# A change to a kernel

A Trainium2 kernel in raw Bass. Each change is traced through the code before it is run; then its result is given, and at the end why.

## The inputs

From the reference program:

~~~python
D_MODEL = 1024
BATCH = 1
SEQ = 256
DEPTH = 2
N_MIXERS = 2
N_GDN_LAYERS = (DEPTH + 1) // 2
N_SB_LAYERS = DEPTH // 2
GDN_HEAD_DIM = 128
GDN_QK_HEADS = D_MODEL // 128
GDN_V_HEADS = 2 * GDN_QK_HEADS
GDN_KEY_DIM = GDN_QK_HEADS * GDN_HEAD_DIM
GDN_VAL_DIM = GDN_V_HEADS * GDN_HEAD_DIM
GDN_CONV_K = 4
GDN_CONV_DIM = 2 * GDN_KEY_DIM + GDN_VAL_DIM
GDN_IN_DIM = GDN_CONV_DIM + GDN_VAL_DIM + 2 * GDN_V_HEADS
GDN_CHUNK = 64
SB_HEAD_DIM = 128
SB_HEADS = D_MODEL // SB_HEAD_DIM
SB_DIM = SB_HEADS * SB_HEAD_DIM
SB_BLOCK = 128
FF_DIM = 7 * D_MODEL // 2
N_EXPERTS = 8
TOP_K = 2
DEEPNORM_ALPHA = (2.0 * DEPTH) ** 0.25
DEEPNORM_BETA = (8.0 * DEPTH) ** -0.25
LN_EPS = 1e-5
RMS_EPS = 1e-6
kernel_name = 'hybrid_gdn_stickbreak_moe_deepnorm'
~~~

The reference program's inputs, by name, type and shape:

~~~text
x: float32 [1, 256, 1024]
gdn_w_in: float32 [1, 1024, 6176]
gdn_conv_w: float32 [1, 4, 4096]
gdn_a_log: float32 [1, 16]
gdn_dt_bias: float32 [1, 16]
gdn_norm_w: float32 [1, 128]
gdn_w_out: float32 [1, 2048, 1024]
sb_w_in: float32 [1, 1024, 3072]
sb_w_out: float32 [1, 1024, 1024]
ffn_w_gate: float32 [1, 1024, 3584]
ffn_w_up: float32 [1, 1024, 3584]
ffn_w_down: float32 [1, 3584, 1024]
moe_router: float32 [1, 1024, 8]
moe_w_gate: float32 [1, 8, 1024, 3584]
moe_w_up: float32 [1, 8, 1024, 3584]
moe_w_down: float32 [1, 8, 3584, 1024]
ln_g: float32 [2, 2, 1024]
ln_b: float32 [2, 2, 1024]
~~~

## The kernel

This version passes the check below. Parts that the changes do not touch are left out, as marked.

~~~python
from contextlib import ExitStack
import concourse.bass as bass
from concourse import mybir
ALU = mybir.AluOpType
ACT = mybir.ActivationFunctionType
AX_X = mybir.AxisListType.X
F32 = mybir.dt.float32
F32R = mybir.dt.float32r
I32 = mybir.dt.int32
ds = bass.ds
P = 128
SEQ = 256
NT = SEQ // P
D = 1024
# ... lines 15 to 24 left out
FF = 3584
FC = FF // 512
NE = 8
TOPK = 2
SBH = 8
HALF = 64
# ... lines 31 to 33 left out
TURNS = BODIES + MAX_OVER + 1
PAIR = HALF + P
ZERO_ROW = TURNS * PAIR
META_ROWS = 13 * P
LIGHT_IDS, HEAVY_IDS, COUNT, NEXT = 0, TURNS, TURNS, 2 * TURNS
# ... lines 39 to 42 left out
RAW = 6
# ... lines 44 to 50 left out
FFN_UNITS = 6 * FC
SBIN_UNITS = 12
SBOUT_UNITS = 4
# ... lines 54 to 56 left out
U_SBOUT = U_SBIN + SBIN_UNITS
U_MOE = U_SBOUT + SBOUT_UNITS
# ... lines 59 to 62 left out
ZS = [c for c, (kind, _) in enumerate(CHUNKS) if kind == "z"]
PASSES = [(0, 0), (1, 0), (0, 1), (1, 1)]
SUB = 32
SB_BANK = [0, 4, 2, 6]
MIX_BANK = [4, 5, 2, 3]
SB_CHUNKS = [(2, 0), (0, 0), (1, 0), (0, 1), (1, 1), (2, 1)]
WIDE_CHUNKS = 3
# ... lines 70 to 75 stand in the diff
SMALL = 16 * 4
class Stages:
    def __init__(self, sem, names, lead=False):
        self.sem = sem
        self.names = list(names)
        self.lead = len(self.names) if lead else 0
        assert len(set(self.names)) == len(self.names)
    def after(self, name, turn=0):
        return turn * len(self.names) + self.names.index(name) + 1 + self.lead
def hybrid_trunk(nc, x, gdn_w_in, gdn_conv_w, gdn_a_log, gdn_dt_bias, gdn_norm_w, gdn_w_out,
                 sb_w_in, sb_w_out, ffn_w_gate, ffn_w_up, ffn_w_down,
                 moe_router, moe_w_gate, moe_w_up, moe_w_down, ln_g, ln_b, out):
    with ExitStack() as ctx:
        def sb(name, shape, dt=F32, where=ctx):
            return where.enter_context(nc.sbuf_tensor(name, shape, dt))
        def sem(name):
            return ctx.enter_context(nc.semaphore(name))
        raw = sb("raw", [P, RAW, UNIT])
# ... lines 94 to 109 left out
        ps = ctx.enter_context(nc.psum_tensor("ps", [P, 8, 512], F32))
# ... lines 111 to 135 left out
        et = raw[:, GRAW:RAW, :].rearrange("p s (h d) -> p (s h) d", d=P)
# ... lines 137 to 181 left out
        fm = ExitStack()
# ... lines 183 to 213 left out
        before = sb("before", [P, NE, NE], F32, fm)
# ... lines 215 to 227 left out
        backi = sb("backi", [P, TOPK * NT], I32, fm)
        minus = sb("minus", [P, NT, 1], F32, fm)
        key, first_at, pos, heavy, row_at, cap, over_row = (sb(n, [P, NE], F32, fm) for n in
                                                            ("key", "first_at", "pos", "heavy", "row_at", "cap", "over_row"))
        next_light = sb("next_light", [P, TURNS], F32, fm)
        block_row = sb("block_row", [P, 2 * TURNS], F32, fm)
# ... lines 234 to 239 stand in the diff
        by_slot = nc.dram_tensor("by_slot", (ZERO_ROW + 1, D), F32, kind="Internal").ap()
        meta_by_slot = nc.dram_tensor("meta_by_slot", (META_ROWS, 2), F32, kind="Internal").ap()
        raw_in = [sem(f"raw_in{i}") for i in range(RAW)]
        hi_done = sem("hi_done")
        first_hi = sem("first_hi")
        first_in = [sem(f"first_in{k}") for k in range(4)]
        lo_done = sem("lo_done")
        unit_used = sem("unit_used")
# ... lines 248 to 260 left out
        S_dve = Stages(sem("S_dve"), ["bal", "cw", "baT", "ba", "xdt", "b1", "sp", "g", "neg", "kdc"])
# ... lines 262 to 306 left out
        R_dve = Stages(sem("R_dve"), ["rwl", "z", "fo", "bf", "ba", "bb", "bc", "nl", "lr", "hr", "lg", "above", "same", "first", "both", "place", "mask",
# ... lines 308 to 312 left out
        K_act = Stages(sem("K_act"), ["h0", "h1"])
# ... lines 314 to 316 left out
        def cols(w, half, c0):
            return w[half * 512:(half + 1) * 512, ds(c0, 512)].rearrange("(k p) n -> p k n", p=P)
# ... lines 319 to 332 left out
        def units(j, turn=0):
            return j + 6 * turn + 1 + CREDIT
        def raw_slot(j):
            return raw[:, (j - U_FFN + GRAW) % RAW if j >= U_FFN else j % GRAW, :]
        def raw_sem(j):
            return raw_in[(j - U_FFN) % RAW] if j >= U_FFN else gdn_in[j % GRAW]
        def raw_count(j, turn=0):
            return 16 * (turn + (j - U_FFN) // RAW + 1) if j >= U_FFN else 16 * (j // GRAW + (j % GRAW > 0))
        block = ctx.enter_context(nc.Block())
        @block.sync
        def _(sp):
            def load(j, turn, src, k):
                sp.wait_ge(lo_done, units(j - (RAW if j >= U_FFN else GRAW), turn))
                sp.dma_start(raw_slot(j).rearrange("p (k n) -> p k n", k=k), src).then_inc(raw_sem(j), 16)
            for t in range(NT):
                sp.dma_start(X[:, t], x[0, t * P:(t + 1) * P, :]).then_inc(x_in[t], 16)
            for k in range(4):
                sp.dma_start(raw_slot(0)[:, k * 512:k * 512 + 512], gdn_w_in[0, k * P:k * P + P, CHUNK_COL["k"]:CHUNK_COL["k"] + 512])\
                  .then_inc(first_in[k], 16)
            for c, (kind, i) in enumerate(CHUNKS):
                for half in range(2):
                    if 2 * c + half:
                        load(2 * c + half, 0, cols(gdn_w_in[0], half, CHUNK_COL[kind] + 512 * i), 4)
                    if 2 * c + half == 2:
                        sp.dma_start(baw, gdn_w_in[0, :, BA0:BA0 + 32].rearrange("(k p) n -> p k n", p=P)).then_inc(small_in, 16)
                        sp.dma_start(cwr, gdn_conv_w[0].rearrange("j (c p) -> (j c) p", p=P)).then_inc(small_in, 16)
                        sp.dma_start(dtb[:], gdn_dt_bias[0].partition_broadcast(P)).then_inc(small_in, 16)
                        sp.dma_start(negA[:], gdn_a_log[0].partition_broadcast(P)).then_inc(small_in, 16)
                if c == 6:
                    sp.wait_ge(cst_step, CST)
                    for r0 in range(0, ZERO_ROW + 1, P):
                        count = min(P, ZERO_ROW + 1 - r0)
                        sp.dma_start(by_slot[r0:r0 + count, :].rearrange("p (a n) -> p a n", n=256),
                                     zeros[0:count].bitcast(F32).unsqueeze(1).broadcast_to([count, 4, 256])).then_inc(zeroed, 16)
                    sp.dma_start(meta_by_slot.rearrange("(p r) c -> p (r c)", p=P),
# ... lines 368 to 370 left out
            sp.wait_ge(inverse_pe.sem, inverse_pe.after("w"))
            sp.wait_ge(diag_done, 4)
            sp.wait_ge(sqo_done, 2 * NG)
            for t in range(NT):
                sp.dma_start(X[:, t], x[0, t * P:(t + 1) * P, :]).then_inc(x_back, 16)
            sp.wait_ge(AV_done, NG)
            def chunk(base, turn, wg, wu, wd, c):
                for i, w in enumerate((wg, wu)):
                    for half in range(2):
                        load(base + 4 + 2 * i + half, turn + c, cols(w, half, (c + 1) * 512), 4)
                for half in range(2):
                    load(base + 8 + half, turn + c, rows(wd, c * 512 + half * 256), 2)
            def first_chunk(base, turn, wg, wu):
                for i, w in enumerate((wg, wu)):
                    for half in range(2):
                        load(base + 2 * i + half, turn, cols(w, half, 0), 4)
            def last_down(base, turn, wd):
                for half in range(2):
                    load(base + 4 + half, turn + FC - 1, rows(wd, (FC - 1) * 512 + half * 256), 2)
            def ffn(base, turn, wg, wu, wd):
                first_chunk(base, turn, wg, wu)
                with sp.Fori(0, FC - 1) as c:
                    chunk(base, turn, wg, wu, wd, c)
                last_down(base, turn, wd)
            ffn(U_FFN, 0, ffn_w_gate[0], ffn_w_up[0], ffn_w_down[0])
            for c, (part, i) in enumerate(SB_CHUNKS):
                for half in range(2):
                    load(U_SBIN + 2 * c + half, 0, cols(sb_w_in[0], half, part * D + 512 * i), 4)
# ... lines 399 to 402 left out
            wd_all = moe_w_down[0].rearrange("e k n -> (e k) n")
            def weights(e):
                return wg_all[ds(e * D, D), :], wu_all[ds(e * D, D), :], wd_all[ds(e * FF, FF), :]
            def slot_rows(r, at, count):
                if isinstance(r, int):
                    sp.wait_ge(K_pe.sem, K_pe.after("x1", r - 1))
# ... lines 409 to 449 stand in the diff
            sp.dma_start(out[0, 0:P, 512:D], X[:, 0, 512:D]).then_inc(out_done, 16)
            sp.wait_ge(ln_dve[3].sem, ln_dve[3].after("b10"))
            sp.dma_start(out[0, P:SEQ, 0:512], X[:, 1, 0:512]).then_inc(out_done, 16)
            sp.wait_ge(z_out, 2)
            sp.dma_start(out[0, P:SEQ, 768:D], X[:, 1, 768:D]).then_inc(out_done, 16)
            sp.wait_ge(ln_dve[3].sem, ln_dve[3].after("b11"))
            sp.dma_start(out[0, P:SEQ, 512:768], X[:, 1, 512:768]).then_inc(out_done, 16)
            sp.wait_ge(out_done, 16 * 5)
        @block.gpsimd
        def _(pool):
# ... lines 460 to 534 left out
            for k in range(TOPK):
                for t in range(NT):
                    at = bass.IndirectOffsetOnAxis(ap=sloti[:, k * NT + t:k * NT + t + 1], axis=0)
# ... lines 538 to 540 left out
            for k in range(TOPK):
                for t in range(NT):
                    at = bass.IndirectOffsetOnAxis(ap=sloti[:, k * NT + t:k * NT + t + 1], axis=0)
# ... lines 544 to 549 left out
            for h in range(2):
                nc.gpsimd.dma_start(light_meta[HALF * h:HALF * h + HALF], pairs[0:HALF]).then_inc(meta_in, 16)
# ... lines 552 to 560 left out
            for k in range(TOPK):
                for t in range(NT):
                    at = bass.IndirectOffsetOnAxis(ap=backi[:, k * NT + t:k * NT + t + 1], axis=0)
# ... lines 564 to 576 left out
        def _(act):
            act.sem_inc(hi_done, 1)
            for S in (dense, moe):
                act.sem_inc(S["s"], 1)
                act.sem_inc(S["hh"], 1)
            def hi(j, turn=0):
                act.wait_ge(raw_sem(j), raw_count(j, turn))
                first = isinstance(turn, int) and turn == 0
                if j < U_FFN:
                    act.wait_ge(unit_used, units(j - SPLIT))
                elif j < U_FFN + 6 and first:
                    if j == U_FFN:
                        act.wait_ge(w1_done, NG)
                    elif j == U_FFN + 1:
                        act.wait_ge(ot_done, 4)
                    elif j == U_FFN + 2:
                        act.wait_ge(ot_done, 8)
                    else:
                        act.wait_ge(unit_used, units(U_FFN - 1))
                elif j < U_SBIN + 2:
                    act.wait_ge(unit_used, units(j - DEEP, turn))
                elif j < U_SBIN + 5:
                    act.wait_ge(unit_used, units(U_SBIN - 2 if j == U_SBIN + 2 else U_SBIN - 1))
                elif j < U_MOE + SPLIT and first:
                    act.wait_ge(unit_used, units(j - SPLIT))
                elif j < U_MOE + DEEP and first:
                    act.wait_ge(mixed, SBH // 2)
                else:
                    act.wait_ge(unit_used, units(j - DEEP, turn))
                nc.scalar.activation(unit_hi(j), raw_slot(j), ACT.Copy).then_inc(hi_done, 1)
            def transposed(k, t, th, banks):
                for half in range(2):
                    act.wait_ge(xt_pe, 4 * k + 2 * t + half + 1)
                    nc.scalar.activation(th[:, 4 * half:4 * half + 4, t * P:(t + 1) * P],
                                         ps[:, banks[t] + half, :].rearrange("p (k s) -> p k s", s=P),
                                         ACT.Copy).then_inc(xt_hi, 1)
            def row_high(t, w):
                nc.scalar.activation(Xh[:, t, w], X[:, t, w], ACT.Copy).then_inc(xh_done, 1)
            def last_normalized(th, banks):
                nc.scalar.activation(warm[:, 2], rw[:, 0, 0:1], ACT.Sqrt, scale=0.0)
                for t in range(NT):
                    act.wait_ge(ln_dve[2].sem, ln_dve[2].after(f"ag{t}"))
                    nc.scalar.activation(sdev[:, t], mv[:, t, 1:2], ACT.Sqrt, bias=LN_EPS).then_inc(ln_act[2].sem, 1)
                    for half in range(2):
# ... lines 621 to 624 left out
                        nc.scalar.activation(th[:, 4 * half:4 * half + 4, t * P:(t + 1) * P],
                                             ps[:, banks[t] + half, :].rearrange("p (k s) -> p k s", s=P),
                                             ACT.Copy).then_inc(xt_hi, 1)
# ... lines 628 to 642 left out
            def first_tap(n):
# ... lines 644 to 648 left out
                act.wait_ge(unit_used, units(2 * c + 1))
# ... lines 650 to 668 left out
            def gate(i):
                c = ZS[i]
                act.wait_ge(unit_used, units(2 * c + 1))
# ... lines 672 to 675 left out
            def squares(done, count, bank, dst, t, h0, sem_, before):
                act.wait_ge(done, count)
# ... lines 678 to 695 left out
            nc.scalar.activation(bah[:], baw, ACT.Copy).then_inc(S_act.sem, 1)
# ... lines 697 to 736 left out
            nc.scalar.activation(rwh, rw[:], ACT.Copy).then_inc(R_act.sem, 1)
# ... lines 738 to 760 left out
            nc.scalar.activation(t11[bb, :, bb], t11[bb, :, 0:SUB], ACT.Copy).then_inc(t11_b, 1)
# ... lines 762 to 785 left out
            def w0_out(gr):
# ... lines 787 to 789 left out
                nc.scalar.activation(ab[:, gr % 2, 0], ps[:, 4 + gr, :], ACT.Copy).then_inc(w0s_done, 1)
            def state_out(gr):
                act.wait_ge(state_pe.sem, state_pe.after("S", gr))
                nc.scalar.activation(ab[:, gr % 2, 1], ps[:, 4 + gr, :], ACT.Copy).then_inc(Ss_done, 1)
# ... lines 794 to 800 left out
            def w1_out(gr):
                act.wait_ge(w1_done, gr + 1)
                nc.scalar.activation(ab[:, gr % 2, 1], ps[:, 4 + gr, :], ACT.Copy).then_inc(w1s_done, 1)
# ... lines 804 to 815 left out
            def out_hi(c):
                act.wait_ge(ot_done, c + 1)
                if c > 3:
                    act.wait_ge(unit_used, units(U_OUT + c - 4))
# ... lines 820 to 873 left out
            def silu(S, n, gate, hs, banks):
                act.wait_ge(unit_used, gate)
                act.wait_ge(S["t"], n + 1)
                nc.scalar.activation(hs[:], ps[:, banks, :], ACT.Silu).then_inc(S["s"], 1)
            def hidden(S, n, hTh, banks):
                act.wait_ge(S["t"], n + 2)
                nc.scalar.activation(hTh[:].rearrange("p t m d -> p t (m d)"), ps[:, banks, :], ACT.Copy).then_inc(S["hh"], 1)
# ... lines 881 to 909 left out
            def values(i):
                act.wait_ge(unit_used, units(U_SBIN + (11 if i else 1)))
                bank = 0 if i else 4
                nc.scalar.activation(vs[:, :, 512 * i:512 * i + 512], ps[:, bank:bank + 2, :], ACT.Copy).then_inc(v_copied, 1)
            def queries(i):
                act.wait_ge(unit_used, units(U_SBIN + (7 if i else 3)))
                bank = 6 if i else 0
                nc.scalar.activation(qTs[:, 4 * i:4 * i + 4, :].rearrange("p (b h) s -> p b (h s)", b=2), ps[:, bank:bank + 2, :],
                                     ACT.Copy, scale=SCALE).then_inc(q_copied, 1)
# ... lines 919 to 929 left out
            def mixed_high(p):
                act.wait_ge(mixed, p + 1)
                nc.scalar.activation(aTh[:, 2 * p:2 * p + 2, :].rearrange("p h s -> p (h s)"), ps[:, MIX_BANK[p], :], ACT.Copy)\
# ... lines 933 to 965 left out
            hi(U_MOE)
            nc.scalar.activation(counting[:, 0, :], LT, ACT.Copy).then_inc(R_act.sem, 1)
            nc.scalar.activation(counting[:, 1, :], ONES, ACT.Copy).then_inc(R_act.sem, 1)
# ... lines 969 to 971 left out
            for k in range(1, 4):
                hi(U_MOE + k)
            for half in range(2):
                act.wait_ge(K_pe.sem, K_pe.after(f"x{half}"))
                nc.scalar.activation(xeh[:, 4 * half:4 * half + 4, :].rearrange("p k s -> p (k s)"), ps[:, 4 + 2 * half, :],
                                     ACT.Copy).then_inc(K_act.sem, 1)
            for k in range(4, 6):
                hi(U_MOE + k)
            def heavy_rows(r):
                for half in range(2):
                    act.wait_ge(K_pe.sem, K_pe.after(f"x{half}", r))
                    nc.scalar.activation(xeh[:, 4 * half:4 * half + 4, :].rearrange("p k s -> p (k s)"), ps[:, 5 + 2 * half, :],
                                         ACT.Copy).then_inc(K_act.sem, 1)
# ... lines 985 to 991 stand in the diff
            def output_sent(r, meta, i, row, count):
                gates = meta[0:count, i, 0:1] if isinstance(i, int) else meta[0:count, ds(i, 1), 0:1].rearrange("p a b -> p (a b)")
                nc.scalar.activation(rows_io[0:count], ps[0:count, 2:4, :].rearrange("p b n -> p (b n)"), ACT.Copy,
                                     scale=gates).then_inc(yh_done, 1)
                act.wait_ge(yh_done, r + 1)
                act.dma_start(by_slot[ds(row, count), :], rows_io[0:count]).then_inc(y_sent, 16)
            def heavy_sent(h, r):
                act.wait_ge(unit_used, units(U_MOE + DOWN[3] + 1, FC * r))
                output_sent(r, heavy_meta, h, h * PAIR + HALF, P)
            def light_copied(r):
                act.wait_ge(unit_used, units(U_MOE + DOWN[3] + 1, FC * r))
                nc.scalar.activation(hs[:, D:2 * D], ps[:, 2:4, :].rearrange("p b n -> p (b n)"), ACT.Copy).then_inc(y_copied, 1)
            def light_sent(l, r):
                act.wait_ge(y_folded, l + 1)
                output_sent(r, light_meta, l + 1, (l + 1) * PAIR, HALF)
            def landed(r):
                act.wait_ge(y_sent, 16 * (r + 1))
                act.sem_inc(y_landed, 1)
            def gate_silu(h, r, c, banks):
                width = 512 * (banks.stop - banks.start)
                act.wait_ge(unit_used, units(U_MOE + UP[c] - 1, FC * r))
# ... lines 1013 to 1015 left out
            def hidden_high(h, c, hh, banks):
                act.wait_ge(moe["t"], 4 * h + c + 2)
                nc.scalar.activation(hh[:].rearrange("p m d -> p (m d)"), ps[:, banks, :].rearrange("p b n -> p (b n)"), ACT.Copy)\
                  .then_inc(moe["hh"], 1)
            def his(r, first, last):
                for k in range(first, last + 1):
                    hi(U_MOE + k, FC * r)
            def heavy_round(h, r, l=None):
                if l is None:
                    his(r, 6, 8)
                else:
                    his(r, 2, 5)
                    light_copied(r - 1)
                    his(r, 6, 8)
                    light_sent(l, r - 1)
                gate_silu(h, r, 0, slice(0, 2))
                his(r, 9, 13)
                hidden_high(h, 0, hTh, slice(6, 8))
                his(r, 14, 16)
# ... lines 1035 to 1037 left out
                his(r, 17, 24)
# ... lines 1039 to 1041 left out
                his(r, 25, 28)
                gate_silu(h, r, 2, slice(0, 2))
                his(r, 29, 34)
                hidden_high(h, 2, hTh, slice(6, 8))
                his(r, 35, 37)
                gate_silu(h, r, 3, slice(0, 1))
                his(r, 38, 40)
                hidden_high(h, 3, hTh_s, slice(6, 7))
# ... lines 1050 to 1055 stand in the diff
                    nc.scalar.activation(hs[:, 0:width], ps[:, 0:width // 512, :].rearrange("p b n -> p (b n)"), ACT.Copy)\
                      .then_inc(light_act.sem, 1)
                def up_copied(c):
                    width = D if c < WIDE_CHUNKS else 512
                    act.wait_ge(unit_used, units(U_MOE + UP[c] + width // 256 - 1, FC * r))
                    nc.scalar.activation(hs[:, D:D + width], ps[:, 4:4 + width // 512, :].rearrange("p b n -> p (b n)"), ACT.Copy)\
                      .then_inc(light_act.sem, 1)
                def silu(c):
                    width = 512 if c < WIDE_CHUNKS else 256
                    act.wait_ge(light_pe.sem, light_pe.after(f"gate{c}", l))
                    if c:
                        act.wait_ge(light_dve.sem, light_dve.after(f"low{c - 1}", l))
                    nc.scalar.activation(act_light[:, 0:width], ps[:, 6, 0:width], ACT.Silu).then_inc(light_act.sem, 1)
                def high(c):
                    width = 512 if c < WIDE_CHUNKS else 256
# ... lines 1071 to 1111 stand in the diff
                nc.scalar.activation(rs["ex"][:], rs["df"][:], ACT.Exp).then_inc(R_act.sem, 1)
            nc.scalar.activation(warm[:, 0], rw[:, 0, 0:1], ACT.Silu)
            heavy_round(0, 0)
            act.wait_ge(meta_in, 16 * 3)
            act.wait_ge(R_dve.sem, R_dve.after("ni"))
            n = act.value_load(idi[0:1, COUNT:COUNT + 1], min_val=BODIES, max_val=BODIES + MAX_OVER)
            with act.Fori(n, TURNS):
                act.sem_inc(y_landed, 2)
# ... lines 1120 to 1126 left out
            act.wait_ge(unit_used, units(U_MOE + DOWN[3] + 1, FC * (2 * n + 1)))
# ... lines 1128 to 1137 left out
        def _(pe):
            pe.sem_inc(unit_used, CREDIT)
            for S in (dense, moe):
                pe.sem_inc(S["t"], 1)
            def split3(o, lh, ll, rh, rl, start, stop):
                nc.tensor.matmul(o, lh, rh, start=start, stop=False, skip_group_check=True)
                nc.tensor.matmul(o, lh, rl, start=False, stop=False, skip_group_check=True)
                return nc.tensor.matmul(o, ll, rh, start=False, stop=stop, skip_group_check=True)
            def stationary_high_first(j, bank, xh, xl):
                def at(m):
                    return ps[:, bank + m // 2, (m % 2) * SEQ:(m % 2 + 1) * SEQ]
                for k in range(4):
                    if j == 0:
                        pe.wait_ge(first_hi, k + 1)
                    elif k == 0:
                        pe.wait_ge(hi_done, j + 1)
                    for m in range(4):
                        w = unit_hi(j)[:, k * 512 + m * P:k * 512 + m * P + P]
                        nc.tensor.matmul(at(m), w, xh[:, 4 * j + k, :], start=j + k == 0 and m % 2 == 0, stop=False,
                                         skip_group_check=True)
                        nc.tensor.matmul(at(m), w, xl[:, 4 * j + k, :], start=False, stop=False, skip_group_check=True)
                pe.wait_ge(lo_done, units(j))
                for m in range(4):
                    for k in range(4):
                        last = nc.tensor.matmul(at(m), unit_lo(j)[:, k * 512 + m * P:k * 512 + m * P + P], xh[:, 4 * j + k, :],
                                                start=False, stop=j == 1 and k == 3, skip_group_check=True)
                last.then_inc(unit_used, 1)
            def stationary(j, half, bank, xh, xl, part):
                pe.wait_ge(lo_done, units(j))
                for m in range(2 * part[0], 2 * part[-1] + 2):
                    o = ps[:, bank + m // 2, (m % 2) * SEQ:(m % 2 + 1) * SEQ]
                    for k in range(4):
                        kk, w = half * 4 + k, slice(k * 512 + m * P, k * 512 + m * P + P)
                        nc.tensor.matmul(o, unit_hi(j)[:, w], xh[:, kk, :], start=kk == 0 and m % 2 == 0, stop=False,
                                         skip_group_check=True)
                        nc.tensor.matmul(o, unit_hi(j)[:, w], xl[:, kk, :], start=False, stop=False, skip_group_check=True)
                        last = nc.tensor.matmul(o, unit_lo(j)[:, w], xh[:, kk, :], start=False, stop=kk == KD - 1,
                                                skip_group_check=True)
                if 1 in part:
                    last.then_inc(unit_used, 1)
# ... lines 1178 to 1183 left out
            def wide(j, turn, half, banks, xh, xl):
                pe.wait_ge(lo_done, units(j, turn))
                for t, bank in enumerate(banks):
                    last = wide_tile(j, half, bank, t, xh, xl)
                return last.then_inc(unit_used, 1)
            def wide_first(j, k, banks, xh, xl, turned):
                turned(0, 1)
                pe.wait_ge(xt_lo, 4 * k + 1)
                pe.wait_ge(lo_done, units(j))
                wide_tile(j, 0, banks[0], 0, xh, xl)
                pe.wait_ge(xt_lo, 4 * k + 2)
                pe.wait_ge(lo_done, units(j + 1))
# ... lines 1196 to 1199 left out
                for half in range(2):
                    pe.wait_ge(xt_lo, 4 * k + 3 + half)
                    wide_tile(j + half, half, banks[1], 1, xh, xl).then_inc(unit_used, 1)
            def last_pair(j, turn, banks, lhs, stop, turned):
                pe.wait_ge(lo_done, units(j, turn))
                for t, bank in enumerate(banks):
                    for half in range(2):
                        for u in range(2):
                            if u == 1 and t == 0 and half == 0:
                                pe.wait_ge(lo_done, units(j + 1, turn))
# ... lines 1210 to 1214 left out
                            if t == 1 and half == 1:
                                last.then_inc(unit_used, 1)
# ... lines 1217 to 1220 left out
            def deep(j, turn, banks, lhs, start, stop, between=None):
                pe.wait_ge(lo_done, units(j, turn))
# ... lines 1223 to 1231 left out
                return last.then_inc(unit_used, 1)
# ... lines 1233 to 1249 left out
            def unit(j, part=(0, 1)):
# ... lines 1251 to 1270 left out
                elif kind == "z":
                    pe.wait_ge(lo_done, units(j))
                    for t in part:
                        last = wide_tile(j, half, bank + t, t, xT0h, xT0l)
                    if 1 in part:
                        last.then_inc(unit_used, 1)
# ... lines 1277 to 1376 left out
            def at(bank, rows, h, w):
# ... lines 1378 to 1388 left out
            for p in range(2):
                up, down = slice(64 * p, 64 * p + SUB), slice(64 * p + SUB, 64 * p + 64)
                pe.wait_ge(y32_done, 2)
                for h in heads:
                    last = nc.tensor.matmul(at(4 + 2 * p, up, h, SUB), y32[down, h, :], ttc[down, h, :], start=True, stop=True,
                                            skip_group_check=True)
# ... lines 1395 to 1399 left out
            for h in heads:
                last = nc.tensor.matmul(at(4, down, h, SUB), ttc[down, h, :], y32[down, h, :], start=True, stop=True,
                                        skip_group_check=True)
# ... lines 1403 to 1408 left out
            for h in heads:
                last = nc.tensor.matmul(at(4, high, h, 64), tt[low, h, high], t11[low, h, :], start=True, stop=True,
                                        skip_group_check=True)
# ... lines 1412 to 1414 left out
            for h in heads:
                if h % 8 == 0:
                    pe.wait_ge(y64_done, 4)
                last = nc.tensor.matmul(at(4, low, h, 64), t11[high, h, :], tt[high, h, high], start=True, stop=True,
                                        skip_group_check=True)
# ... lines 1420 to 1520 left out
            def ffn(base):
# ... lines 1522 to 1557 left out
                pe.wait_ge(S["hl"], FC + 1)
# ... lines 1559 to 1562 left out
            def scores(p):
# ... lines 1564 to 1567 left out
                for i in range(2):
                    h, bank = 2 * p + i, SB_BANK[p] + i
                    nc.tensor.matmul(ps[:, bank, 0:SEQ], kTs[:, h, 0:P], qTs[:, h, :], start=True, stop=False,
                                     skip_group_check=True)
                    last = nc.tensor.matmul(ps[:, bank, SEQ:384], kTs[:, h, P:SEQ], qTs[:, h, P:SEQ], start=False, stop=False,
                                            skip_group_check=True)
                last.then_inc(score_done, 1)
            def later_keys(p):
                pe.wait_ge(plus_dve.sem, plus_dve.after("cut", p))
                for i in range(2):
# ... lines 1578 to 1580 left out
                    last = nc.tensor.matmul(ps[:, bank, SEQ:384], NGE, spl[:, h, 2, :], start=False, stop=True,
                                            skip_group_check=True)
# ... lines 1583 to 1702 left out
            def wide_part(j, turn, part, bank, xh, xl):
                pe.wait_ge(lo_done, units(j, turn))
# ... lines 1705 to 1710 left out
                last.then_inc(unit_used, 1)
            def rows_ready(r, half):
                pe.wait_ge(K_act.sem, K_act.after(f"h{half}", r))
                pe.wait_ge(K_dve.sem, K_dve.after(f"l{half}", r))
            def heavy_round(h, r, l=None):
                T = FC * r
                up_bank, turn_bank = 4, 6
                def gate(c, parts):
                    if parts[0] == 0:
                        pe.wait_ge(moe["s"], 4 * h + c + 1)
                    for part in parts:
                        if c < WIDE_CHUNKS:
                            wide_part(U_MOE + GATE[c] + part, T, part, 0, xeh, xel)
                        else:
                            wide(U_MOE + GATE[c] + part, T, part, (0,), xeh, xel)
                def up(c):
                    pe.wait_ge(moe["h"], 4 * h + c + 1)
                    if c < WIDE_CHUNKS:
                        for part in range(4):
                            wide_part(U_MOE + UP[c] + part, T, part, up_bank, xeh, xel)
                    else:
                        for half in range(2):
                            wide(U_MOE + UP[c] + half, T, half, (up_bank,), xeh, xel)
                def turned(c):
                    pe.wait_ge(moe["h"], 4 * h + c + 2)
                    pe.wait_ge(moe["hl"], 4 * h + c + 1)
                    tiles = 8 if c < WIDE_CHUNKS else 4
# ... lines 1738 to 1741 left out
                def down(c, parts):
                    pe.wait_ge(moe["hl"], 4 * h + c + 2)
                    for part in parts:
                        deep(U_MOE + DOWN[c] + part, T, (2,), lambda t, k: (hTh[:, 2 * part + k, :], hTl[:, 2 * part + k, :]),
                             c + part == 0, False)
                def light_folded():
                    pe.wait_ge(y_copied, l + 1)
                    for half in range(2):
                        w = slice(D + half * 512, D + half * 512 + 512)
                        last = nc.tensor.matmul(ps[0:HALF, 2 + half, :], fold[:], hs[:, w], start=True, stop=True)
# ... lines 1752 to 1779 left out
                pe.wait_ge(lo_done, units(U_MOE + DOWN[3] + 1, T))
                for half in range(2):
                    for u in range(2):
                        for k in range(2):
                            w = slice(k * D + half * 512, k * D + half * 512 + 512)
                            last = split3(ps[:, 2 + half, :], hTh_s[:, 2 * u + k, :], hTl_s[:, 2 * u + k, :],
                                          unit_hi(U_MOE + DOWN[3] + u)[:, w], unit_lo(U_MOE + DOWN[3] + u)[:, w], False, False)
                        if half == 1:
                            last.then_inc(unit_used, 1)
                    if half == 0:
                        last.then_inc(y_half, 1)
            def light_round(l, r, last_round=False):
                T = FC * r
                def both(bank, tile, j, w, start):
                    nc.tensor.matmul(ps[:, bank, :], tile, unit_hi(j)[:, w], start=start, stop=False, skip_group_check=True)
                    return nc.tensor.matmul(ps[0:HALF, bank, :], tile[:, 0:HALF], unit_lo(j)[:, w], start=False, stop=False,
                                            skip_group_check=True)
                def project(c, at, parts, bank):
# ... lines 1798 to 1804 stand in the diff
                                    w = slice(k * D + half * 512, k * D + half * 512 + 512)
                                    last = both(bank + half, xs_light[:, kk, :], j, w, kk == 0)
                        else:
                            for k in range(4):
                                kk = 4 * part + k
                                last = both(bank, xs_light[:, kk, :], j, slice(k * 512, k * 512 + 512), kk == 0)
                        last.then_inc(unit_used, 1)
                def gate(c, parts):
                    if c and parts[0] == 0:
                        pe.wait_ge(light_act.sem, light_act.after(f"gate{c - 1}", l))
                    project(c, GATE[c], parts, 0)
                def up(c):
                    if c:
                        pe.wait_ge(light_act.sem, light_act.after(f"up{c - 1}", l))
                    project(c, UP[c], range(4 if c < WIDE_CHUNKS else 2), 4)
                def folded(c, at, bank):
                    for m in range(8 if c < WIDE_CHUNKS else 4):
                        last = nc.tensor.matmul(ps[:, bank, m * HALF:(m + 1) * HALF], hs[:, at + m * P:at + (m + 1) * P], fold[:],
# ... lines 1823 to 1829 left out
                def up_folded(c):
# ... lines 1831 to 1833 left out
                    folded(c, D, 7 if c < WIDE_CHUNKS else 4).then_inc(light_pe.sem, 1)
                def down(c, parts):
                    pe.wait_ge(light_dve.sem, light_dve.after(f"low{c}", l))
                    for part in parts:
                        j = U_MOE + DOWN[c] + part
                        pe.wait_ge(lo_done, units(j, T))
                        for half in range(2):
                            for k in range(2):
                                w = slice(k * D + half * 512, k * D + half * 512 + 512)
                                last = both(2 + half, h_light[c][:, 2 * part + k, :], j, w, c + part + k == 0)
                        last.then_inc(unit_used, 1)
# ... lines 1845 to 1874 left out
                pe.wait_ge(lo_done, units(U_MOE + DOWN[3] + 1, T))
                for half in range(2):
                    for u in range(2):
                        for k in range(2):
                            w = slice(k * D + half * 512, k * D + half * 512 + 512)
                            last = both(2 + half, hTh_s[:, 2 * u + k, :], U_MOE + DOWN[3] + u, w, False)
                        if half == 1:
                            last.then_inc(unit_used, 1)
# ... lines 1883 to 1898 left out
        def _(dve):
            V = nc.vector
            dve.sem_inc(lo_done, CREDIT)
            for S in (dense, moe):
                dve.sem_inc(S["h"], 1)
                dve.sem_inc(S["hl"], 1)
            def lo(j, turn=0):
                dve.wait_ge(hi_done, j + 6 * turn + 1)
                V.tensor_tensor(unit_lo(j), raw_slot(j), unit_hi(j).bitcast(F32),
                                ALU.subtract).then_inc(lo_done, 1)
# ... lines 1909 to 1917 left out
            def layer_norm(k, y_banks, y_unit, th=None, tl=None, banks=None):
# ... lines 1919 to 1921 left out
                def residual(t, h):
                    if t + h == 2:
                        dve.wait_ge(unit_used, units(y_unit))
# ... lines 1925 to 2054 left out
            dve.wait_ge(S_dve.sem, S_dve.after("sp"))
# ... lines 2056 to 2220 left out
            def hidden(S, n, up, hs, banks):
                dve.wait_ge(unit_used, up)
# ... lines 2223 to 2249 left out
            def keys(i):
                dve.wait_ge(unit_used, units(U_SBIN + (9 if i else 5)))
# ... lines 2252 to 2306 left out
            first = iota[:, 0:NE]
            V.memset(ids[:], 0.0).then_inc(R_dve.sem, 1)
            V.tensor_tensor(fold[:], IDENT[:, 0:HALF], IDENT[:, HALF:P], ALU.add).then_inc(R_dve.sem, 1)
            V.tensor_tensor(before[:], first.unsqueeze(1).broadcast_to([P, NE, NE]),
                            first.unsqueeze(2).broadcast_to([P, NE, NE]), ALU.is_lt).then_inc(R_dve.sem, 1)
            V.tensor_scalar(base[:], first, 0.0, 16.0 * SEQ, ALU.is_equal, ALU.mult).then_inc(R_dve.sem, 1)
            dve.wait_ge(R_dve.sem, R_dve.after("ba"))
            V.tensor_tensor(base[:], base[:], first, ALU.add).then_inc(R_dve.sem, 1)
            V.tensor_scalar(first_at[:], first, 0.0, -float((NE - HEAVY_AT) * PAIR), ALU.is_equal, ALU.mult)\
             .then_inc(R_dve.sem, 1)
            V.tensor_scalar(next_light[:], iota[:, 0:TURNS], float(PAIR), 2.0 * PAIR, ALU.mult, ALU.add).then_inc(R_dve.sem, 1)
            V.tensor_scalar(block_row[:, 0:TURNS], iota[:, 0:TURNS], float(PAIR), None, ALU.mult).then_inc(R_dve.sem, 1)
# ... lines 2319 to 2321 left out
            def heavy_rows(r):
                for half in range(2):
                    dve.wait_ge(K_act.sem, K_act.after(f"h{half}", r))
# ... lines 2325 to 2328 left out
            def light_rows(r):
                dve.wait_ge(K_act.sem, K_act.after("h1", r))
                V.tensor_tensor(xs_light[:, :, HALF:P], ps[:, 5, :].rearrange("p (k s) -> p k s", s=HALF),
                                xs_light[:, :, 0:HALF].bitcast(F32), ALU.subtract).then_inc(K_dve.sem, 2)
# ... lines 2333 to 2346 left out
            step("first", V.tensor_tensor(same[:], same[:], before[:].unsqueeze(1).broadcast_to([P, NT, NE, NE]), ALU.mult))
# ... lines 2348 to 2473 left out
            def gate_times_up(h, r, c, banks):
                width = 512 * (banks.stop - banks.start)
                dve.wait_ge(unit_used, units(U_MOE + UP[c] + (3 if c < WIDE_CHUNKS else 1), FC * r))
# ... lines 2477 to 2483 left out
            def los(r, first, last):
                for k in range(first, last + 1):
                    lo(U_MOE + k, FC * r)
            def heavy_round(h, r):
                los(r, 6 if isinstance(h, int) else 2, 9)
                gate_times_up(h, r, 0, slice(4, 6))
                los(r, 10, 13)
                hidden_low(h, 0, hTh, hTl, slice(6, 8))
                los(r, 14, 18)
# ... lines 2493 to 2495 left out
                los(r, 19, 24)
# ... lines 2497 to 2499 left out
                los(r, 25, 30)
                gate_times_up(h, r, 2, slice(4, 6))
                los(r, 31, 34)
                hidden_low(h, 2, hTh, hTl, slice(6, 8))
                los(r, 35, 38)
                gate_times_up(h, r, 3, slice(4, 5))
                los(r, 39, 40)
                hidden_low(h, 3, hTh_s, hTl_s, slice(6, 7))
# ... lines 2508 to 2513 stand in the diff
                    dve.wait_ge(light_pe.sem, light_pe.after(f"up{c}", l))
                    V.tensor_tensor(act_light[:, 0:width], act_light[:, 0:width], ps[:, 7 if c < WIDE_CHUNKS else 4, 0:width],
                                    ALU.mult).then_inc(light_dve.sem, 1)
                def low(c):
                    width = 512 if c < WIDE_CHUNKS else 256
# ... lines 2519 to 2542 stand in the diff
            dve.wait_ge(meta_in, 16 * 3)
            dve.wait_ge(tokens_done, 1)
            n = dve.value_load(idi[0:1, COUNT:COUNT + 1], min_val=BODIES, max_val=BODIES + MAX_OVER)
            scatter_matrix()
            with dve.Fori(0, n) as i:
                light_round(i, 2 * i + 1)
# ... lines 2549 to 2568 left out
~~~

## The check

Each version is built for the chip and then run in the instruction-level simulator with its race detector on. The run must end, and the outputs must be finite and agree with the reference within bounds. A version can fail by a data race, a semaphore race, a deadlock, NaN or inf, wrong values, a read of memory that it has not written, or a refusal by the build. The simulator fills memory that was never written with NaN and refuses most reads of bytes that still belong to an earlier tile. The race detector takes semaphore waits and drains, with what follows from them, as order. Queue order serves between TensorE's matmuls and transposes, except in the row-tile case below; on another engine it does not order a compute instruction's write after an earlier compute instruction's read, whatever the distance. It also counts as data races, when nothing orders them, two engines on one PSUM bank and 32-partition quadrant, reads included; two matmuls from different row tiles of one tiling mode into one bank and quadrant; and two Pool instructions in which different Q7 cores both read or both write the same 16 partitions, the cores being counted from each operand's start partition. A wait on an engine's compute instruction covers its earlier compute instructions. Most reads of SBUF or PSUM bytes last written under another tensor's name are refused, padding included.

## Change 1, to the kernel above

~~~diff
--- before.py
+++ after.py
@@ -70,6 +70,8 @@
 GATE = [0, 8, 20, 32]
 UP = [4, 12, 24, 34]
 DOWN = [16, 28, 36, 40]
+PLAIN_PART = 2
+PLAIN = [GATE[c] + PLAIN_PART for c in range(WIDE_CHUNKS)]
 CST_ZEROS = 1
 CST_IDENT = 3
 CST = 15
@@ -234,6 +236,7 @@
         lesser = sb("lesser", [P, NE, NE], F32, fm)
         in_block, over_in_block = (sb(n, [P, 2 * TURNS, NE], F32, fm) for n in ("in_block", "over_in_block"))
         fold = sb("fold", [P, HALF], F32, fm)
+        xs_plain = sb("xs_plain", [P, 2, HALF], F32, fm)
         fm.close()
         xs_light = xeh[:]
         h_light = (hTh, hTl, hTh, hTh_s)
@@ -409,41 +412,46 @@
                 else:
                     sp.wait_ge(y_sent, 16 * (r - 1))
                 sp.dma_start(rows_io[0:count], by_slot[ds(at, count), :]).then_inc(rows_sem, 16)
-            def wide_in(r, w, at, c0):
+            def raw_free(r, k, light):
+                if light and k - RAW in PLAIN:
+                    sp.wait_ge(unit_used, units(U_MOE + k - RAW, FC * r))
+            def wide_in(r, w, at, c0, light):
                 for part in range(4):
+                    raw_free(r, at + part, light)
                     load(U_MOE + at + part, FC * r, wide_cols(w, part, c0), 2)
             def narrow_in(r, w, at, c0):
                 for half in range(2):
                     load(U_MOE + at + half, FC * r, cols(w, half, c0), 4)
-            def down_in(r, w, at, r0, count):
+            def down_in(r, w, at, r0, count, light):
                 for part in range(count):
+                    raw_free(r, at + part, light)
                     load(U_MOE + at + part, FC * r, rows(w, r0 + 256 * part), 2)
-            def expert(r, e, rows_after=None):
+            def expert(r, e, light, rows_after=None):
                 wg, wu, wd = weights(e)
                 for c in range(WIDE_CHUNKS):
-                    wide_in(r, wg, GATE[c], c * D)
-                    wide_in(r, wu, UP[c], c * D)
+                    wide_in(r, wg, GATE[c], c * D, light)
+                    wide_in(r, wu, UP[c], c * D, light)
                     if c:
-                        down_in(r, wd, DOWN[c - 1], (c - 1) * D, 4)
+                        down_in(r, wd, DOWN[c - 1], (c - 1) * D, 4, light)
                 narrow_in(r, wg, GATE[3], WIDE_CHUNKS * D)
                 narrow_in(r, wu, UP[3], WIDE_CHUNKS * D)
-                down_in(r, wd, DOWN[2], 2 * D, 4)
+                down_in(r, wd, DOWN[2], 2 * D, 4, light)
                 if rows_after:
                     at, count = rows_after
                     if isinstance(r, int):
                         sp.wait_ge(sent, 16 * TOPK * NT)
                     slot_rows(r + 1, at, count)
-                down_in(r, wd, DOWN[3], WIDE_CHUNKS * D, 2)
+                down_in(r, wd, DOWN[3], WIDE_CHUNKS * D, 2, light)
             def expert_of(b):
                 return sp.value_load(idi[0:1, b:b + 1] if isinstance(b, int) else idi[0:1, ds(b, 1)], min_val=0, max_val=NE - 1)
-            expert(0, 0, (PAIR, HALF))
+            expert(0, 0, False, (PAIR, HALF))
             sp.wait_ge(R_dve.sem, R_dve.after("ni"))
             n = sp.value_load(idi[0:1, COUNT:COUNT + 1], min_val=BODIES, max_val=BODIES + MAX_OVER)
             with sp.Fori(0, n) as i:
-                expert(2 * i + 1, expert_of(i + LIGHT_IDS + 1), ((i + 1) * PAIR + HALF, P))
+                expert(2 * i + 1, expert_of(i + LIGHT_IDS + 1), True, ((i + 1) * PAIR + HALF, P))
                 after = sp.value_load(idi[0:1, ds(i + NEXT, 1)], min_val=0, max_val=(TURNS - 1) * PAIR)
-                expert(2 * i + 2, expert_of(i + HEAVY_IDS + 1), (after, HALF))
-            expert(2 * n + 1, expert_of(LIGHT_IDS))
+                expert(2 * i + 2, expert_of(i + HEAVY_IDS + 1), False, (after, HALF))
+            expert(2 * n + 1, expert_of(LIGHT_IDS), True)
             sp.wait_ge(ln_dve[3].sem, ln_dve[3].after("b00"))
             sp.dma_start(out[0, 0:P, 0:512], X[:, 0, 0:512]).then_inc(out_done, 16)
             sp.wait_ge(z_out, 1)
@@ -985,7 +993,9 @@
             def light_rows(r):
                 act.wait_ge(K_pe.sem, K_pe.after("x1", r))
                 nc.scalar.activation(xs_light[:, :, 0:HALF], ps[:, 5, :].rearrange("p (k s) -> p k s", s=HALF), ACT.Copy)\
-                  .then_inc(K_act.sem, 2)
+                  .then_inc(K_act.sem, 1)
+                plain = slice(2 * PLAIN_PART * HALF, (2 * PLAIN_PART + 2) * HALF)
+                nc.scalar.activation(xs_plain[:].rearrange("p k s -> p (k s)"), ps[:, 5, plain], ACT.Copy).then_inc(K_act.sem, 1)
             def last_output(half):
                 nc.scalar.activation(Yh[:, 512 * half:512 * half + 512], ps[:, 2 + half, :], ACT.Copy,
                                      scale=light_meta[:, 0, 0:1]).then_inc(yh_done, 1)
@@ -1050,6 +1060,13 @@
                 his(r, 41, 43)
                 light_rows(r + 1)
             def light_round(l, r, last=False):
+                def light_his(first, last):
+                    for k in range(first, last + 1):
+                        if k in PLAIN:
+                            act.wait_ge(raw_sem(U_MOE + k), raw_count(U_MOE + k, FC * r))
+                            act.sem_inc(hi_done, 1)
+                        else:
+                            hi(U_MOE + k, FC * r)
                 def gate_copied(c):
                     width = D if c < WIDE_CHUNKS else 512
                     act.wait_ge(unit_used, units(U_MOE + UP[c] - 1, FC * r))
@@ -1071,41 +1088,41 @@
                     act.wait_ge(light_dve.sem, light_dve.after(f"times{c}", l))
                     nc.scalar.activation(h_light[c][:, :, 0:HALF], act_light[:, 0:width].rearrange("p (m s) -> p m s", s=HALF),
                                          ACT.Copy).then_inc(light_act.sem, 1)
-                his(r, 2, 5)
+                light_his( 2, 5)
                 heavy_sent(l, r - 1)
-                his(r, 6, 8)
+                light_his( 6, 8)
                 gate_copied(0)
-                his(r, 9, 12)
+                light_his( 9, 12)
                 up_copied(0)
-                his(r, 13, 14)
+                light_his( 13, 14)
                 silu(0)
-                his(r, 15, 16)
+                light_his( 15, 16)
                 high(0)
                 gate_copied(1)
                 landed(r - 1)
-                his(r, 17, 20)
+                light_his( 17, 20)
                 up_copied(1)
-                his(r, 21, 23)
+                light_his( 21, 23)
                 silu(1)
-                his(r, 24, 25)
+                light_his( 24, 25)
                 high(1)
-                his(r, 26, 28)
+                light_his( 26, 28)
                 gate_copied(2)
-                his(r, 29, 32)
+                light_his( 29, 32)
                 up_copied(2)
-                his(r, 33, 34)
+                light_his( 33, 34)
                 silu(2)
-                his(r, 35, 35)
+                light_his( 35, 35)
                 high(2)
-                his(r, 36, 37)
+                light_his( 36, 37)
                 gate_copied(3)
-                his(r, 38, 39)
+                light_his( 38, 39)
                 up_copied(3)
                 silu(3)
-                his(r, 40, 41)
+                light_his( 40, 41)
                 high(3)
                 if not last:
-                    his(r, 42, 43)
+                    light_his( 42, 43)
                     heavy_rows(r + 1)
             def gate_ratio():
                 act.wait_ge(R_dve.sem, R_dve.after("df"))
@@ -1798,7 +1815,13 @@
                     for part in parts:
                         j = U_MOE + at + part
                         pe.wait_ge(lo_done, units(j, T))
-                        if c < WIDE_CHUNKS:
+                        if at + part in PLAIN:
+                            for k in range(2):
+                                for half in range(2):
+                                    w = slice(k * D + half * 512, k * D + half * 512 + 512)
+                                    last = nc.tensor.matmul(ps[0:HALF, bank + half, :], xs_plain[:, k, :], raw_slot(j)[:, w],
+                                                            start=False, stop=False, skip_group_check=True)
+                        elif c < WIDE_CHUNKS:
                             for k in range(2):
                                 kk = 2 * part + k
                                 for half in range(2):
@@ -2508,6 +2531,13 @@
                 los(r, 41, 43)
                 light_rows(r + 1)
             def light_round(l, r, last=False):
+                def light_los(first, last):
+                    for k in range(first, last + 1):
+                        if k in PLAIN:
+                            dve.wait_ge(hi_done, U_MOE + k + 6 * FC * r + 1)
+                            dve.sem_inc(lo_done, 1)
+                        else:
+                            lo(U_MOE + k, FC * r)
                 def times_up(c):
                     width = 512 if c < WIDE_CHUNKS else 256
                     dve.wait_ge(light_act.sem, light_act.after(f"silu{c}", l))
@@ -2519,24 +2549,24 @@
                     dve.wait_ge(light_act.sem, light_act.after(f"high{c}", l))
                     V.tensor_tensor(h_light[c][:, :, HALF:P], act_light[:, 0:width].rearrange("p (m s) -> p m s", s=HALF),
                                     h_light[c][:, :, 0:HALF].bitcast(F32), ALU.subtract).then_inc(light_dve.sem, 1)
-                los(r, 2, 15)
+                light_los( 2, 15)
                 times_up(0)
-                los(r, 16, 16)
+                light_los( 16, 16)
                 low(0)
-                los(r, 17, 23)
+                light_los( 17, 23)
                 times_up(1)
-                los(r, 24, 25)
+                light_los( 24, 25)
                 low(1)
-                los(r, 26, 34)
+                light_los( 26, 34)
                 times_up(2)
-                los(r, 35, 35)
+                light_los( 35, 35)
                 low(2)
-                los(r, 36, 40)
+                light_los( 36, 40)
                 times_up(3)
-                los(r, 41, 41)
+                light_los( 41, 41)
                 low(3)
                 if not last:
-                    los(r, 42, 43)
+                    light_los( 42, 43)
                     dve.wait_ge(light_dve.sem, light_dve.after("low3", l))
                     heavy_rows(r + 1)
             heavy_round(0, 0)
~~~

### Trace

1. Hunks in order.
   - Constants: PLAIN_PART = 2. With `GATE = [0, 8, 20, 32]` and three wide chunks, PLAIN = [2, 10, 22].
   - New SBUF tensor `xs_plain` [P, 2, 64] F32 on `fm`, 512 bytes per partition.
   - SP: `raw_free` waits on `unit_used` before some light loads; a `light` flag is threaded through.
   - ACT `light_rows`: one increment of 2 on K_act becomes two increments of 1, the second on a copy from PSUM bank 5 to `xs_plain`.
   - ACT `light_his`: for plain units a wait on `raw_sem` and `act.sem_inc(hi_done, 1)` replace the activation.
   - PE `project`: plain units multiply `xs_plain` by `raw_slot(j)` into ps[0:64], banks 0 and 1.
   - DVE `light_los`: a wait on hi_done and `dve.sem_inc(lo_done, 1)` replace the subtraction.

2. Numbering. A round has 6·FC = 42 units, 0 to 41, and `units(j, FC*r)` adds 42r. Light ACT and DVE calls cover 2..43; units 0 and 1 were covered by the heavy round's 41..43. 42 and 43 are the next heavy round's 0 and 1, and neither is in PLAIN. Ranges 2-5, 6-8, 9-12, ... 40-41, 42-43 are unchanged, so each unit still gives one hi_done and one lo_done. The value waited for, `U_MOE + k + 6 * FC * r + 1`, equals the one in `lo`, namely `j + 6 * turn + 1`. The initial `act.sem_inc(hi_done, 1)` fits unit 0 being paced by `first_hi` instead, so there is no offset.

3. Which values go into the plain product? `light_rows` reads bank 5 as 8 blocks of 64. The slice is 2·2·64 = 256 to 384, blocks 4 and 5. In `project`, part 2 has kk = 4 and 5, and `w` is `k * D + half * 512`, the same columns as the split branch. Start flags: part 0 has `kk == 0` with start on each bank, so the plain part accumulates with start=False. The split form puts high activations in output rows 0:64 and low ones in 64:128, to be added by `fold`. The full product in rows 0:64 alone is therefore complete: rows 64:128 simply gain nothing from part 2. Values close.

4. Operand legality. Both `raw` and `xs_plain` are F32, each with 128 contraction rows; 64 stationary columns, 512 moving columns, one bank of output. The passing `light_folded` multiplies `hs` by the F32 tensor `fold` into 64 output rows, and `both` already writes ps[0:HALF]. Contraction spans all 128 rows, so there is no change of row tile. The ACT copy reads PSUM as fp32 and writes SBUF, which the Trainium skill allows.

5. Could K_act's split let DVE into bank 5 while ACT still reads it? K_act has names h0 and h1, so after("h1", r) = 2r + 2 (plus any lead). DVE waits `K_act.after("h1", r)`, now reached only when the second copy is complete. Its read of bank 5 follows both ACT reads. DVE then adds 2 to K_dve, so a PE wait on either of its stages follows both copies too. The start of the PE light round is left out; its use of split rows needs that DVE result, written in `xs_light[:, :, HALF:P]`.

6. `xs_plain` lifetime. First write: heavy_round(0, 0) ends in light_rows(1), filling all 2·64 elements on every partition under that name. First read: unit 2 of round 1. Rewriting for round 3 happens after `K_pe.after("x1", 3)`, and a wait on that PE instruction covers round 1's matmuls. The last light round 2n+1 is filled by heavy round 2n. Although `fm.close()` follows the allocation, `fold` is in the same position and is used through the rounds; printed lines after the close take views, create DRAM tensors and semaphores, and allocate no SBUF tensor.

7. Can a DMA overwrite `raw` while PE reads it? Slots repeat every 6, so unit 2 is followed by 8, 10 by 16, 22 by 28. `raw_free` fires at k = 8 (wide_in, GATE[1]), 16 (down_in, DOWN[0]) and 28 (down_in, DOWN[1]). All are in functions that call it with `light`; the narrow loads 32..35 need none, since 26..29 are not plain. It waits `units(U_MOE + k - RAW, FC * r)` on unit_used, signalled by the last matmul of the unit. The write after read closes.

8. Can PE read before the DMA lands? ACT waits `raw_count` for the full 16s, increments hi_done; DVE waits that, increments lo_done; PE waits `units(j, T)`. The chain carries the DMA's completion to PE.

9. Does the new SP wait close a cycle? For unit 8: ACT sits at light_his(6, 8) until PE finishes 2. Unit 2 needs hi/lo steps 0..2, issued before, and no gate copy for c = 0. For 16: ACT sits at light_his(15, 16) after silu(0). Unit 10 in gate(1) needs `gate0`, copied before unit 9, plus lo_done up to 10. DVE supplies that in light_los(2, 15), before times_up(0). For 28: ACT sits after high(1). Unit 22 needs `gate1`, copied before 17, and units 16..19, which need low(0); DVE gets there before 17..23. The exact PE sequence, 1845 to 1874, is left out, but unit counts force unit order and no printed wait points forward.

10. Do bare increments race with engine increments on one semaphore? Round 1: `hi(9)` is an activation carrying hi_done; `act.sem_inc(hi_done, 1)` for 10 follows after only a raw_sem wait. The Trainium skill's PSUM page warns that an increment on a sequencer instruction can fire while an earlier engine instruction is in flight. If it did, DVE's wait for 9 could be met by unit 10's increment, and `unit_hi(9)` be read half written. DVE has the same shape: `lo(9)`, then `dve.sem_inc(lo_done, 1)`.

11. Test step 10 against the stated check: a wait on an engine's compute instruction covers its earlier compute instructions. If the bare increment counts as an instruction of ACT in that sense, reaching unit 10's value covers activation 9, and increments from one engine arrive in queue order. The printed code does not show what `sem_inc` emits, nor a drain beside it. The earlier bare increments there come before any work or on `y_landed`, so they settle nothing. On the check's rule this closes; on the chip's description it stays the weak place.

12. Unit buffers: skipping `hi` and `lo` for 10 leaves `unit_hi(10)` stale, and the plain branch does not read it. Later writers of that slot still wait unit_used counts, which include the plain unit through `last.then_inc(unit_used, 1)`. Space grows by 512 bytes; the total cannot be formed.

13. Weighing. Values, raw slot reuse, bank 5 and the SP waits all close on printed lines. The riskiest new access is PE reading `raw_slot(j)`, closed by `raw_free` on one side and the raw_sem, hi_done, lo_done chain on the other. The leftover doubt is the bare increments on hi_done and lo_done, which would show as a semaphore race. The forecast is a pass, with that doubt held open.

Verdict before the run: it passes the check (chance of passing: 62 in 100).

### Result

The version failed with a semaphore race.

~~~text
SemaphoreRace: Activation (I-2514) increments semaphore 106:hi_done from 134 to 135 and is not ordered after DVE (I-10460)'s wait for it >= 131, which can be met by Activation (I-2464) (incremented it to 131) and also by this update: on hardware the wait may pass after either.
~~~

## Trying a fix

Step 10 named the fault; step 11 wrongly dismissed it. Activation's bare increment 134 to 135 follows neither DVE's wait for 131 nor I-2464's completion. It needs an own-count wait first. `light_los` repeats the slip on `lo_done`, so both helpers need one.

~~~diff
--- before.py
+++ after.py
@@ -1065,4 +1065,5 @@
                         if k in PLAIN:
                             act.wait_ge(raw_sem(U_MOE + k), raw_count(U_MOE + k, FC * r))
+                            act.wait_ge(hi_done, U_MOE + k + 6 * FC * r)
                             act.sem_inc(hi_done, 1)
                         else:
@@ -2536,4 +2537,5 @@
                         if k in PLAIN:
                             dve.wait_ge(hi_done, U_MOE + k + 6 * FC * r + 1)
+                            dve.wait_ge(lo_done, units(U_MOE + k - 1, FC * r))
                             dve.sem_inc(lo_done, 1)
                         else:
~~~

Each wait asks for exactly the count reached before unit k, so the bare increment follows every increment already counted. Those increments come from earlier instructions of the same engine, so no cycle arises, and no count or buffer changes. The risks left are a fault in the plain operands or raw slots that this race hid, and a few more register expressions in the loops. A pass is likelier than not. Chance of passing: 80 in 100.

The patched version passed the check.

The run confirms that the two waits clear the reported race and that the plain operands and raw slots pass too; it was not run on a chip. The patch cures the fault and keeps the whole change, giving up only that a plain unit's increment may run ahead of earlier activations or subtractions. Neither hunk was tested alone, so the `lo_done` race is not proven. Step 11 did not wholly dismiss the doubt: it kept "the weak place" on a chip.

## Why change 1 failed

For a wait for at least a count, an increment that the wait did not count, but by which the wait can also be met in place of one that it counted, is safe only when ordered after the wait, or after the increments that it counted; the message applies this rule. The Trainium skill's PSUM page gives the mechanism: a sequencer increment needs prior instructions only dispatched, so a chip can be harmed too. Before the change each printed increment on these counters hung on its engine instruction, apart from the initial ones, which precede any work.

The trace in hindsight. Step 10 found the place and the mechanism, down to a half-written `unit_hi(9)`. Step 11 closed it on the check's rule: "increments from one engine arrive in queue order". That stretched the rule that a wait on an engine's compute instruction covers its earlier compute instructions to a sequencer increment, although step 10 had just cited the page's warning against that.

The printed code would have shown it: plain units have only a `raw_sem` wait before `act.sem_inc(hi_done, 1)`, and that wait is met by a DMA, not by earlier activations. The load of a plain unit waits on `lo_done` for the unit six before, so that path orders nothing of DVE's waits for the units between.

Step 8's chain follows the DMA to PE, but does not show that a bare increment is counted last: a wait for the preceding unit can be met by it. Step 13 named a semaphore race as the leftover doubt yet forecast a pass.

To carry over. When an engine instruction carrying a semaphore increment is replaced by a bare `sem_inc` on the same counter, check, for each wait that did not count the bare increment but that it could help to meet, that it is ordered after that wait or after the increments that the wait counted. Having the issuing engine first wait for the counter to reach all its earlier increments is one way; queue order alone does not give this.
